# A change to a kernel

A Trainium2 kernel in Tile. Each change is traced through the code before it is run; then its result is given, and at the end why.

## The inputs

From the reference program:

~~~python
D_MODEL = 1024
BATCH = 1
SEQ = 256
DEPTH = 2
CHUNK = 64
Q_BLOCK = 128
N_MIXERS = 3
N_HEADS = 16
HEAD_DIM = D_MODEL // N_HEADS
INNER = N_HEADS * HEAD_DIM
IDX_HEADS = 8
IDX_DIM = 64
TOPK_MAX = 256
DIFF_HEADS = N_HEADS // 2
DIFF_DIM = HEAD_DIM
ROPE_THETA = 10000.0
LN_EPS = 1e-5
RMS_EPS = 1e-5
ALPHA = (2.0 * DEPTH) ** 0.25
BETA = (8.0 * DEPTH) ** -0.25
A_IN = 4 * INNER + IDX_HEADS * IDX_DIM + IDX_HEADS + IDX_DIM
B_IN = 4 * INNER
C_IN = 4 * INNER
N_MEM = 256
GRID_W = 64
EPS = 1e-6
FOURIER_GROUPS = 4
FOURIER_GROUP_DIM = D_MODEL // 8
FOURIER_WIDTH = FOURIER_GROUPS * FOURIER_GROUP_DIM
NA_HEADS = 4
NA_HEAD_DIM = D_MODEL // 8
NA_WIDTH = NA_HEADS * NA_HEAD_DIM
NA_KH = 8
NA_KW = 16
AB_IN_WIDTH = FOURIER_WIDTH + 3 * NA_WIDTH
AB_OUT_WIDTH = FOURIER_WIDTH + NA_WIDTH
CONV_WIDTH = 3
XA_HEADS = 4
XA_HEAD_DIM = D_MODEL // XA_HEADS
D_FF = 2 * D_MODEL
N_EVEN = (DEPTH + 1) // 2
N_ODD = DEPTH // 2
_drawn_inputs = setup_inputs
def setup_inputs(seed=0):
    out = dict(first_inputs(seed))
    for name, value in second_inputs(seed + 1).items():
        if name != "x":
            out[name + "_2"] = value
    return out
def setup_inputs(seed=0):
    import zlib
    import numpy as np
    out = dict(_drawn_inputs(seed))
    spreads = {}
    factors = {'rpb_2': 8.0, 'xa_norm_g_2': 3.354, 'ffn_conv_b_2': 3.534}
    for name, (base, spread) in spreads.items():
        noise = np.random.default_rng([zlib.crc32(name.encode()), seed]).standard_normal(out[name].shape)
        drawn = base * np.exp(spread * noise) if base else spread * noise
        out[name] = __import__('jax').numpy.asarray(drawn.astype(out[name].dtype))
    for name, factor in factors.items():
        out[name] = (out[name] * factor).astype(out[name].dtype)
    return out
~~~

## The kernel

This version passes the check below. Parts that the changes do not touch are left out, as marked.

~~~python
from contextlib import ExitStack
import numpy as np
import concourse.bass as bass
import concourse.tile as tile
from concourse import mybir
from concourse._compat import with_exitstack
F32 = mybir.dt.float32
F32R = mybir.dt.float32r
AF = mybir.ActivationFunctionType
OP = mybir.AluOpType
AX = mybir.AxisListType
S = 256
D = 1024
KT = D // 128
HEADS = 16
ALPHA = 4.0 ** 0.25
NEG = -1e30
OUT_OF_REACH = -3.0e38
TAKEN = -3.3e38
COLS = {}
_n = 0
for _name, _w in (("mem", 8), ("mix0", 8), ("mix1", 8), ("xa0", 8), ("xa1", 8), ("ffn0", 8), ("ffn1", 8),
# ... lines 23 to 25 left out
N_COLS = _n
@with_exitstack
def kernel_body(ctx: ExitStack, tc: tile.TileContext, I, out, dbg=None):
    nc = tc.nc
    V, A, T, G = nc.vector, nc.scalar, nc.tensor, nc.gpsimd
    const = ctx.enter_context(tc.tile_pool(name="const", bufs=1))
    hpool = ctx.enter_context(tc.tile_pool(name="hpool", bufs=1))
    big = ctx.enter_context(tc.tile_pool(name="big", bufs=11))
    wrp = ctx.enter_context(tc.tile_pool(name="wrp", bufs=4))
    whp = ctx.enter_context(tc.tile_pool(name="whp", bufs=5))
    wlp = ctx.enter_context(tc.tile_pool(name="wlp", bufs=5))
    sm = ctx.enter_context(tc.tile_pool(name="sm", bufs=3))
    tiny = ctx.enter_context(tc.tile_pool(name="tiny", bufs=6))
    psum = ctx.enter_context(tc.tile_pool(name="psum", bufs=1, space=bass.MemoryType.PSUM))
    ctx.enter_context(tc.manual_schedule(engines={mybir.EngineType.PE}))
    def b8(name, shape, dt=F32):
        return big.tile(shape, dt, tag="b8", name=name)
    def ps_proj(shape):
        return psum.tile(shape, F32, tag="pj", name="pj", bufs=4)
    def ps_logit(shape):
        return psum.tile(shape, F32, tag="lg", name="lg", bufs=2)
    def ps_trans(shape):
        return psum.tile(shape, F32, tag="tp", name="tp", bufs=1)
    def ps_out(shape):
        return psum.tile(shape, F32, tag="po", name="po", bufs=1)
    def s1(name, shape, dt=F32):
        return sm.tile(shape, dt, tag="s1", name=name, bufs=3)
    def s15(name, shape, dt=F32):
        return sm.tile(shape, dt, tag="s15", name=name, bufs=6)
    def s2(name, shape, dt=F32):
        return sm.tile(shape, dt, tag="s2", name=name, bufs=6)
    def s25(name, shape, dt=F32):
        return sm.tile(shape, dt, tag="s25", name=name, bufs=2)
    h = hpool.tile([128, 2, D], F32, name="h")
# ... lines 60 to 62 left out
    ident = const.tile([128, 128], F32, name="ident")
    nc.scalar.dma_start(ident, I["ident"])
    rope = const.tile([128, 2, 2, 2, 32], F32, name="rope")
    nc.scalar.dma_start(rope, I["rope"].rearrange("(t p) a b c -> p t a b c", p=128))
    cols = const.tile([128, N_COLS], F32, name="cols")
    nc.scalar.dma_start(cols, I["cols"])
    bmask = const.tile([128, 128], F32, name="bmask")
    nc.scalar.dma_start(bmask, I["bmask"])
    half = const.tile([128, 1], F32, name="half")
    V.memset(half, -0.5)
    ones = const.tile([128, 256], F32, name="ones")
    V.memset(ones, 1.0)
    def col(name, i):
        o, w = COLS[name]
        return cols[:, o + i:o + i + 1]
    def wview(name):
        return I[name].rearrange("(k p) n -> p k n", p=128)
    def weight(src):
        p, k, n = src.shape
        raw = wrp.tile([128, k, n], F32, tag="wr", name="wr")
        nc.sync.dma_start(raw, src)
        step = k // 2
        hs, ls = [], []
        for a in range(0, k, step):
            hi = whp.tile([128, step, n], F32R, tag="wh", name="wh")
            lo = wlp.tile([128, step, n], F32R, tag="wl", name="wl")
            A.activation(hi, raw[:, a:a + step], AF.Copy)
            V.tensor_tensor(lo, raw[:, a:a + step], hi.bitcast(F32), OP.subtract)
            hs.append(hi)
            ls.append(lo)
        every = slice(None)
        return (lambda i, cs=every: hs[i // step][:, i % step, cs]), (lambda i, cs=every: ls[i // step][:, i % step, cs])
    def split(hi, lo, src):
        A.activation(hi, src, AF.Copy)
        V.tensor_tensor(lo, src, hi.bitcast(F32), OP.subtract)
    def run(units):
        for u in units:
            u[1]()
    def weave(main, side):
        total = sum(u[0] for u in main)
        seen, done, j = set(), 0.0, 0
        n = len(side)
        for u in main:
            u[1]()
            done += u[0]
            if len(u) > 2:
                seen.add(u[2])
            while j < n and done * (n + 1) >= (j + 1) * total and (side[j][1] is None or side[j][1] in seen):
                side[j][0]()
                j += 1
        while j < n:
            side[j][0]()
            j += 1
    def label(units, name):
        c, f = units[-1][:2]
        units[-1] = (c, f, name)
        return units
    def proj_t(wsrc, n0, xT, evac):
        xh, xl = xT
        st = {}
        us = []
        def begin():
            st["w"] = weight(wsrc[:, :, n0:n0 + 256])
            st["ps"] = ps_proj([128, 2, 256])
        def part(f, ks, lo):
            fs = slice(f * 128, f * 128 + 128)
            (wh, wl), ps = st["w"], st["ps"]
            for k in ks:
                if lo:
                    T.matmul(ps[:, f], wl(k, fs), xh[:, k], start=False, stop=(k == KT - 1))
                else:
                    T.matmul(ps[:, f], wh(k, fs), xh[:, k], start=(k == 0), stop=False)
                    T.matmul(ps[:, f], wh(k, fs), xl[:, k], start=False, stop=False)
        def unit(i):
            f, j = divmod(i, 3)
            def go():
                if i == 0:
                    begin()
                part(f, range(KT) if j == 2 else range(4 * j, 4 * j + 4), j == 2)
                if i == 5:
                    evac(st["ps"])
            return go
        return [(870, unit(i)) for i in range(6)]
    def proj_x(wsrc, pieces, xT, evac, kc=4):
        xh, xl = xT
        c0, c1 = pieces[0][0], pieces[-1][1]
        st = {}
        us = []
        def unit(k0, t, pi):
            a, b = pieces[pi]
            cs = slice(a - c0, b - c0)
            ts = slice(t * 128, t * 128 + 128)
            def go():
                if t == 0 and pi == 0:
                    if k0 == 0:
                        st["b"] = [[ps_proj([128, d - c]) for (c, d) in pieces] for _ in range(2)]
                    st["w"] = weight(wsrc[:, k0:k0 + kc, c0:c1])
                wh, wl = st["w"]
                o = st["b"][t][pi]
                for k in range(kc):
                    T.matmul(o, xh[:, k0 + k, ts], wh(k, cs), start=(k0 + k == 0), stop=False)
                    T.matmul(o, xl[:, k0 + k, ts], wh(k, cs), start=False, stop=False)
                for k in range(kc):
                    T.matmul(o, xh[:, k0 + k, ts], wl(k, cs), start=False, stop=(k0 + k == KT - 1))
                if k0 + kc == KT and pi == len(pieces) - 1:
                    evac(t, st["b"][t])
            return (3 * kc * (b - a) * 0.422, go)
        return [unit(k0, t, pi) for k0 in range(0, KT, kc) for t in range(2) for pi in range(len(pieces))]
    def proj_out(wname, xT, groups):
        w = wview(wname)
        xh, xl = xT
        st = {"b": {}, "w": {}}
        res = []
        for gi, k0 in enumerate(groups):
            first, end = gi == 0, gi == len(groups) - 1
            order = [(t, c) for t in range(2) for c in range(2)] if end else [(t, c) for c in range(2) for t in range(2)]
            def unit(t, c, lo, k0=k0, first=first, end=end, gi=gi):
                ts = slice(t * 128, t * 128 + 128)
                def go():
                    if t == 0 and not lo:
                        st["w"][c] = weight(w[:, k0:k0 + 4, c * 512:c * 512 + 512])
                    if first and not lo:
                        st["b"][t, c] = ps_proj([128, 512])
                    wh, wl = st["w"][c]
                    o = st["b"][t, c]
                    for k in range(4):
                        if lo:
                            T.matmul(o, xh(k0 + k, ts), wl(k), start=False, stop=(end and k == 3))
                        else:
                            T.matmul(o, xh(k0 + k, ts), wh(k), start=(first and k == 0), stop=False)
                            T.matmul(o, xl(k0 + k, ts), wh(k), start=False, stop=False)
                return (860 if lo else 1720, go)
            res.append([unit(t, c, lo) for t, c in order for lo in (False, True)])
        return res, st["b"]
    def power(var):
        r = tiny.tile([128, 1], F32, name="rstd")
        G.tensor_tensor(r, var, half, OP.pow)
        return r
    def sumsq(src, ssq, c):
        junk = s2("junk", [128, 512])
        A.activation(junk, src[:, c * 512:c * 512 + 512], AF.Square, scale=1.0 / 32.0, accum_out=ssq[:, c:c + 1])
    def rms_r(ssq):
        v = tiny.tile([128, 1], F32, name="ms")
        V.tensor_scalar(v, ssq[:, 0:1], ssq[:, 1:2], 1e-6, op0=OP.add, op1=OP.add)
        return power(v)
    def trans_half(xT, s, t, q, gname):
        xh, xl = xT
        ts = slice(t * 128, t * 128 + 128)
        ps = ps_logit([128, 4, 128])
        for i in range(4):
            k = 4 * q + i
            T.transpose(ps[:, i], s[:, k * 128:k * 128 + 128], ident)
        if gname is None:
            ks = slice(4 * q, 4 * q + 4)
            split(xh[:, ks, ts], xl[:, ks, ts], ps)
        else:
            for i in range(4):
                k = 4 * q + i
                A.activation(xh[:, k, ts], ps[:, i], AF.Copy, scale=col(gname, k))
                V.scalar_tensor_tensor(xl[:, k, ts], ps[:, i], col(gname, k), xh[:, k, ts].bitcast(F32),
                                       op0=OP.mult, op1=OP.subtract)
    def new_xT():
        return b8("xh", [128, KT, 256], F32R), b8("xl", [128, KT, 256], F32R)
    def add_rms(bank, t, gname=None):
        ssq = tiny.tile([128, 2], F32, name="ssq")
        for c in range(2):
            cs = slice(c * 512, c * 512 + 512)
            V.tensor_tensor(h[:, t, cs], bank[t, c], h[:, t, cs], OP.add)
            sumsq(h[:, t], ssq, c)
        return rms_r(ssq)
    def scaled(dst, src, r):
        for c in range(2):
            cs = slice(c * 512, c * 512 + 512)
            V.tensor_scalar(dst[:, cs], src[:, cs], r, None, op0=OP.mult)
        return dst
    def add_ln(bank, t, layer, gb):
        st = tiny.tile([128, 2, 6], F32, name="bnst")
# ... lines 240 to 243 left out
        mv = tiny.tile([128, 2], F32, name="mv")
        V.bn_aggr(mv, st)
        ve = tiny.tile([128, 1], F32, name="ms")
        V.tensor_scalar(ve, mv[:, 1:2], 1e-5, None, op0=OP.add)
        r = power(ve)
        for c in range(2):
            cs = slice(c * 512, c * 512 + 512)
            V.tensor_scalar(h[:, t, cs], h[:, t, cs], mv[:, 0:1], r, op0=OP.subtract, op1=OP.mult)
            V.tensor_tensor(h[:, t, cs], h[:, t, cs], gb[:, 0, cs], OP.mult)
            V.tensor_tensor(h[:, t, cs], h[:, t, cs], gb[:, 1, cs], OP.add)
    def ln_params(layer):
        gb = b8("lngb", [128, 2, D])
        for i, nm in enumerate(("ln_g", "ln_b")):
            src = I[nm]
            nc.scalar.dma_start(gb[:, i], bass.AP(tensor=src.tensor, offset=src.offset + layer * D, ap=[[0, 128], [1, D]]))
        return gb
    def boundary(last, bank, gname, fill, ln=None):
        xT = new_xT()
        gb = ln_params(ln) if ln is not None else None
        xn = b8("xn", [128, 2, D]) if gname is not None else None
        src = {}
        def norm(t):
            if ln is not None:
                add_ln(bank, t, ln, gb)
                if gname is None:
                    src[t] = h[:, t]
                    return
                ssq = tiny.tile([128, 2], F32, name="ssq")
                for c in range(2):
                    sumsq(h[:, t], ssq, c)
                r = rms_r(ssq)
            else:
                r = add_rms(bank, t)
            src[t] = scaled(xn[:, t], h[:, t], r)
        run(last[:4])
        norm(0)
        run(last[4:])
        norm(1)
        n = len(fill)
        cut = (2 * n + 2) // 3
        a, b = fill[:cut // 3], fill[cut // 3:cut]
        run(a)
        for q in range(2):
            trans_half(xT, src[0], 0, q, gname)
        run(b)
        for q in range(2):
            trans_half(xT, src[1], 1, q, gname)
        run(fill[cut:])
        return xT
    def dump(n):
        if dbg is not None and dbg == n:
            nc.sync.dma_start(out.rearrange("(t p) d -> p t d", p=128), h)
            return True
        return False
    KV = {}
    def memory():
        mem = b8("mem", [128, 2, D])
        nc.sync.dma_start(mem, I["mem"].rearrange("(t p) d -> p t d", p=128))
        xT = KV["m"] = (b8("mh", [128, KT, 256], F32R), b8("ml", [128, KT, 256], F32R))
        us = []
        for t in range(2):
            ssq = tiny.tile([128, 2], F32, name="ssq")
# ... lines 306 to 311 left out
    def kv_units(layer):
        w = wview(f"xa_wkv{layer}")
        def lazily(us, part, nm, shape):
            f = us[0][1]
            def first():
                KV[layer, part] = b8(nm, shape)
                f()
            us[0] = (us[0][0], first)
            return us
        us = []
        for i in range(4):
            def evac(ps, i=i):
                A.activation(KV[layer, "k"][:, 2 * i:2 * i + 2], ps, AF.Copy)
# ... lines 325 to 328 left out
            def evac(t, bk, i=i):
                A.activation(KV[layer, "v"][:, t, i * 512:i * 512 + 512], bk[0], AF.Copy)
# ... lines 331 to 334 left out
    def fill(us):
        got, res = 0, []
        while filler and got < us * 1000:
            res += filler.pop(0)
            got = sum(u[0] for u in res)
        return res
    def rotate(dst, ps, t, nh):
        v = ps.rearrange("p (h a d) -> p h a d", a=2, d=32)
        tmp = s2("ropet", [128, nh, 2, 32])
        c = rope[:, t, 0][:, None].to_broadcast([128, nh, 2, 32])
        s = rope[:, t, 1][:, None].to_broadcast([128, nh, 2, 32])
        d = dst.rearrange("p (h a d) -> p h a d", a=2, d=32)
        V.tensor_tensor(d, v, c, OP.mult)
        V.tensor_tensor(tmp, v[:, :, ::-1], s, OP.mult)
        V.tensor_tensor(d, d, tmp, OP.add)
    def heads_T(dstT, f0, src, t, nf):
        ps = ps_trans([128, nf, 128])
        for i in range(nf):
            T.transpose(ps[:, i], src[:, i * 128:i * 128 + 128], ident)
        A.activation(dstT[:, f0:f0 + nf, t * 128:t * 128 + 128], ps, AF.Copy)
    SEGS = ((0, 0, 128), (1, 128, 256))
    def head_steps(weights_of, qT, kT, v, sg, gate, oh, ol):
        st = {}
        def logits(hd):
            pb, f = (hd % 2) * 64, hd // 2
            ps = ps_logit([128, 384])
            T.matmul(ps[:, 0:128], qT[pb:pb + 64, f, 0:128], kT[pb:pb + 64, f, 0:128], start=True, stop=True)
            T.matmul(ps[:, 128:384], qT[pb:pb + 64, f, 128:256], kT[pb:pb + 64, f, 0:256], start=True, stop=True)
            st["P", hd] = weights_of(ps)
        def trans(hd):
            P = st.pop(("P", hd))
            pt_ps = ps_trans([128, 384])
            for i in range(3):
                T.transpose(pt_ps[:, i * 128:i * 128 + 128], P[:, i * 128:i * 128 + 128], ident)
            pt = st["pt", hd] = s15("pt", [128, 384])
            A.activation(pt, pt_ps, AF.Copy)
        def values(hd):
            pt = st.pop(("pt", hd))
            if hd % 2 == 0:
                st["po"] = ps_out([128, 256])
            po = st["po"]
            pb, f = (hd % 2) * 64, hd // 2
            hs = slice(hd * 64, hd * 64 + 64)
            T.matmul(po[pb:pb + 64, 0:256], v[:, 0, hs], pt[:, 0:256], start=True, stop=False)
            T.matmul(po[pb:pb + 64, 128:256], v[:, 1, hs], pt[:, 256:384], start=False, stop=True)
            if hd % 2 == 1:
                og = s1("og", [128, 256])
                if gate == 1.0:
                    V.tensor_tensor(og, po, sg[:, f], OP.mult)
                else:
                    V.scalar_tensor_tensor(og, po, gate, sg[:, f], op0=OP.mult, op1=OP.mult)
                split(oh[:, f], ol[:, f], og)
        return logits, trans, values
    def pipeline(steps, heads, after, after_v):
        logits, trans, values = steps
        res = []
        for i in range(heads + 1):
            if i < heads:
                res.append((lambda i=i: logits(i), after(i)))
            if i > 0:
                res.append((lambda i=i: trans(i - 1), None))
                res.append((lambda i=i: values(i - 1), after_v(i - 1)))
        return res
    def layer_a(xT):
        w = wview("w_in_a")
        qiT = b8("qiT", [128, 4, 256])
        kiT = s1("kiT", [128, 256])
        wi = const.tile([128, 2, 8], F32, name="wi")
        irots = {}
        def idx_evac(t, bk):
            raw = s25("iraw", [128, 584])
            A.activation(raw[:, :292], bk[0], AF.Copy)
            A.activation(raw[:, 292:], bk[1], AF.Copy)
            V.tensor_scalar(wi[:, t], raw[:, 512:520], 8.0 ** -0.5, None, op0=OP.mult)
            rot = irots[t] = s25("irot", [128, 640])
            rotate(rot[:, :512], raw[:, :512], t, 8)
            rotate(rot[:, 512:576], raw[:, 520:584], t, 1)
            V.tensor_copy(rot[:, 576:640], rot[:, 512:576])
        def idx_T(t):
            heads_T(qiT, 0, irots[t][:, :512], t, 4)
            heads_T(kiT[:, None], 0, irots[t][:, 512:640], t, 1)
        mask = const.tile([128, 384], F32, name="amask")
        acc = mask
        def score(hd):
            pb, f = (hd % 2) * 64, hd // 2
            ps = ps_logit([128, 384])
            for t, o, n in SEGS:
                T.matmul(ps[:, o:o + n], qiT[pb:pb + 64, f, t * 128:t * 128 + 128], kiT[pb:pb + 64, 0:n], start=True, stop=True)
            rel = s15("lgs", [128, 384])
            A.activation(rel, ps, AF.Relu, scale=0.125)
            for t, o, n in SEGS:
                if hd == 0:
                    V.tensor_scalar(acc[:, o:o + n], rel[:, o:o + n], wi[:, t, 0:1], None, op0=OP.mult)
                else:
                    V.scalar_tensor_tensor(acc[:, o:o + n], rel[:, o:o + n], wi[:, t, hd:hd + 1], acc[:, o:o + n],
                                           op0=OP.mult, op1=OP.add)
            if hd == 7:
                V.memset(acc[0:64, 64:128], OUT_OF_REACH)
                V.memset(acc[0:64, 128 + 192:128 + 256], OUT_OF_REACH)
                for r in range(8):
                    for t, o, n in SEGS:
                        m8 = tiny.tile([128, 8], F32, name="m8")
                        V.max(m8, acc[:, o:o + n])
                        V.match_replace(acc[:, o:o + n], m8, acc[:, o:o + n], TAKEN)
                V.tensor_scalar(mask, acc, TAKEN, NEG, op0=OP.is_gt, op1=OP.mult)
        qT = b8("qT", [128, KT, 256])
        kT = b8("kT", [128, KT, 256])
        v = b8("v", [128, 2, D])
        sg = b8("sg", [128, KT, 256])
        oh = b8("oh", [128, KT, 256], F32R)
        ol = b8("ol", [128, KT, 256], F32R)
        rots = {}
        def qk_half(nm, base, c):
            def evac(t, bk):
                rot = rots[nm, c, t] = s2("rot", [128, 512])
                rotate(rot, bk[0], t, 8)
            return proj_x(w, [(base + c * 512, base + c * 512 + 512)], xT, evac)
        def qk_T(nm, c, units):
            dst = qT if nm == "q" else kT
            tr = [(440, lambda t=t: heads_T(dst, 4 * c, rots.pop((nm, c, t)), t, 4)) for t in range(2)]
            return units[:2] + [tr[0]] + units[2:3] + [tr[1] + ((nm, c),)] + units[3:]
        def v_half(c):
            def evac(t, bk):
                A.activation(v[:, t, c * 512:c * 512 + 512], bk[0], AF.Copy)
            return proj_x(w, [(2048 + c * 512, 2048 + c * 512 + 512)], xT, evac)
        def g_piece(i):
            def evac(ps):
                e = s2("sige", [128, 2, 256])
                A.activation(e, ps, AF.Tanh, scale=0.5)
                V.scalar_tensor_tensor(sg[:, 2 * i:2 * i + 2], e, 1.0, ps, op0=OP.add, op1=OP.mult)
            return label(proj_t(w, 3072 + i * 256, xT, evac), ("g", i))
        def weights_of(ps):
            lg = s15("lgs", [128, 384])
            mx = tiny.tile([128, 2], F32, name="mx")
            for t, o, n in SEGS:
                V.tensor_tensor_reduce(out=lg[:, o:o + n], in0=ps[:, o:o + n], in1=mask[:, o:o + n], scale=1.0,
                                       scalar=-3e38, op0=OP.add, op1=OP.max, accum_out=mx[:, t:t + 1])
            nm = tiny.tile([128, 2], F32, name="nm")
            V.tensor_scalar(nm, mx, -0.125, None, op0=OP.mult)
            P = s15("P", [128, 384])
            sums = tiny.tile([128, 2], F32, name="sums")
            for t, o, n in SEGS:
                A.activation(P[:, o:o + n], lg[:, o:o + n], AF.Exp, bias=nm[:, t:t + 1], scale=0.125,
                             accum_out=sums[:, t:t + 1])
            rec = tiny.tile([128, 2], F32, name="rec")
            V.reciprocal(rec, sums)
            for t, o, n in SEGS:
                V.tensor_scalar(P[:, o:o + n], P[:, o:o + n], rec[:, t:t + 1], None, op0=OP.mult)
            return P
        run(proj_x(w, [(4096, 4388), (4388, 4680)], xT, idx_evac, kc=2))
        side = [(lambda t=t: idx_T(t), None) for t in range(2)] + [(lambda i=i: score(i), None) for i in range(8)]
        weave(qk_half("k", 1024, 0) + qk_T("k", 0, qk_half("q", 0, 0)), side)
        groups, bank = proj_out("w_out_a", (lambda k, ts: oh[:, k, ts], lambda k, ts: ol[:, k, ts]), (0, 4))
        side = pipeline(head_steps(weights_of, qT, kT, v, sg, 0.5, oh, ol), HEADS,
                        lambda i: ("q", i // 8), lambda i: ("g", i // 4))
        main = (qk_T("q", 0, v_half(0)) + g_piece(0) + g_piece(1) + qk_half("k", 1024, 1) + qk_T("k", 1, qk_half("q", 0, 1))
                + qk_T("q", 1, v_half(1)) + g_piece(2) + g_piece(3) + groups[0])
        weave(main, side)
        return groups[1], bank
    def layer_b(xT):
        w = wview("w_in_b")
        qT = b8("qT", [128, KT, 256])
        kT = b8("kT", [128, KT, 256])
        v = b8("v", [128, 2, D])
        sg = b8("sg", [128, KT, 256])
        oh = b8("oh", [128, KT, 256], F32R)
        ol = b8("ol", [128, KT, 256], F32R)
        segs = ((0, 128, 0), (128, 256, 129))
        def qk_piece(nm, i):
            dst, base = (qT, 0) if nm == "q" else (kT, 1024)
            def evac(ps):
                A.activation(dst[:, 2 * i:2 * i + 2], ps, AF.Copy)
            return label(proj_t(w, base + i * 256, xT, evac), (nm, i))
        def v_half(c):
            def evac(t, bk):
                A.activation(v[:, t, c * 512:c * 512 + 512], bk[0], AF.Copy)
            return proj_x(w, [(2048 + c * 512, 2048 + c * 512 + 512)], xT, evac)
        def g_piece(i):
            def evac(ps):
                e = s2("sige", [128, 2, 256])
                A.activation(e, ps, AF.Sigmoid)
                V.tensor_tensor(sg[:, 2 * i:2 * i + 2], ps, e, OP.mult)
            return label(proj_t(w, 3072 + i * 256, xT, evac), ("g", i))
        def weights_of(ps):
            for o in (0, 256):
                V.tensor_tensor(ps[:, o:o + 128], ps[:, o:o + 128], bmask, OP.add)
            beta = s15("P", [128, 384])
            u = s15("lgs", [128, 384])
            A.activation(u, ps, AF.Sigmoid, scale=-0.125)
            A.activation(beta, ps, AF.Sigmoid, scale=0.125)
            st = s15("st", [128, 386])
            V.memset(st[:, 128:386:257], 1.0)
            for o, n, so in segs:
                V.tensor_tensor_scan(st[:, so:so + n][:, ::-1], u[:, o:o + n][:, ::-1], ones[:, :n], 1.0, OP.mult, OP.mult)
            for o, n, so in segs:
                V.tensor_tensor(beta[:, o:o + n], beta[:, o:o + n], st[:, so + 1:so + 1 + n], OP.mult)
            return beta
        run(qk_piece("k", 0) + qk_piece("q", 0))
        groups, bank = proj_out("w_out_b", (lambda k, ts: oh[:, k, ts], lambda k, ts: ol[:, k, ts]), (0, 4))
        side = pipeline(head_steps(weights_of, qT, kT, v, sg, 1.0, oh, ol), HEADS,
                        lambda i: ("q", i // 4) if i >= 4 else None, lambda i: ("g", i // 4))
        main = v_half(0)
        main += qk_piece("k", 1) + qk_piece("q", 1) + g_piece(0) + g_piece(1)
        main += qk_piece("k", 2) + qk_piece("q", 2) + qk_piece("k", 3) + qk_piece("q", 3)
        main += v_half(1) + g_piece(2) + g_piece(3) + groups[0]
        weave(main, side)
        return groups[1], bank
    def softmax(ps, scale, bias=None):
        mx = tiny.tile([128, 2], F32, name="mx")
        if bias is not None:
            lg = s2("lg2", [128, 2, 256])
            V.scalar_tensor_tensor(lg, ps, scale, bias, op0=OP.mult, op1=OP.add)
            scale = 1.0
        else:
            lg = ps
        V.tensor_reduce(mx, lg, AX.X, OP.max)
        nm = tiny.tile([128, 2], F32, name="nm")
        V.tensor_scalar(nm, mx, -scale, None, op0=OP.mult)
        P = s2("P2", [128, 2, 256])
        sums = tiny.tile([128, 2], F32, name="sums")
        for t in range(2):
            A.activation(P[:, t], lg[:, t], AF.Exp, bias=nm[:, t:t + 1], scale=scale, accum_out=sums[:, t:t + 1])
        rec = tiny.tile([128, 2], F32, name="rec")
        V.reciprocal(rec, sums)
        for t in range(2):
            V.tensor_scalar(P[:, t], P[:, t], rec[:, t:t + 1], None, op0=OP.mult)
        return P
    def trans_P(P):
        pt_ps = ps_trans([128, 2, 256])
        for t in range(2):
            for k in range(2):
                T.transpose(pt_ps[:, k, t * 128:t * 128 + 128], P[:, t, k * 128:k * 128 + 128], ident)
        pt = s2("pt2", [128, 2, 256])
        A.activation(pt, pt_ps, AF.Copy)
        return pt
    def mix0(xT):
# ... lines 571 to 577 left out
        oh = b8("oh", [128, KT, 256], F32R)
        ol = b8("ol", [128, KT, 256], F32R)
        qk = b8("naqk", [128, 8, 256])
# ... lines 581 to 583 left out
        st = {}
        def qk_piece(i):
            def evac(ps):
                A.activation(qk[:, 2 * i:2 * i + 2], ps, AF.Copy)
            return label(proj_t(w, 512 + i * 256, xT, evac), ("qk", i))
        def z_piece(i):
            def evac(ps):
                A.activation(zf[:, 2 * i:2 * i + 2], ps, AF.Copy)
            return label(proj_t(w, i * 256, xT, evac), ("z", i))
        def v_all():
            def evac(t, bk):
                A.activation(v[:, t], bk[0], AF.Copy)
            return label(proj_x(w, [(1536, 2048)], xT, evac), "v")
        def logits(hd):
            ps = ps_logit([128, 2, 256])
            for t in range(2):
                T.matmul(ps[:, t], qk[:, hd, t * 128:t * 128 + 128], qk[:, 4 + hd], start=True, stop=True)
            st["P", hd] = softmax(ps, 128.0 ** -0.5, bias[:, hd])
        def trans(hd):
            st["pt", hd] = trans_P(st.pop(("P", hd)))
        def values(hd):
            pt = st.pop(("pt", hd))
            po = ps_out([128, 256])
            for k in range(2):
                T.matmul(po, v[:, k, hd * 128:hd * 128 + 128], pt[:, k], start=(k == 0), stop=(k == 1))
            og = s1("og", [128, 256])
            V.tensor_copy(og, po)
            split(oh[:, 4 + hd], ol[:, 4 + hd], og)
        def four1(g):
            z = st["z", g] = s2("zcs", [128, 2, 256])
            ps = ps_logit([128, 2, 256])
            for t in range(2):
                T.matmul(ps[:, t], zf[:, g, t * 128:t * 128 + 128], dft_d.rearrange("p a d -> p (a d)"), start=True, stop=True)
            A.activation(z, ps, AF.Copy)
        def four2(g):
            z = st.pop(("z", g))
            po = ps_out([128, 256])
            n = 0
            for t in range(2):
                for a in range(2):
                    T.matmul(po, z[:, t, a * 128:a * 128 + 128], dft_s[:, a, t], start=(n == 0), stop=(n == 3))
                    n += 1
            og = s1("og", [128, 256])
            V.tensor_scalar(og, po, float((256.0 * 128.0) ** -0.5), None, op0=OP.mult)
            split(oh[:, g], ol[:, g], og)
        groups, bank = proj_out("w_out_ab", (lambda k, ts: oh[:, k, ts], lambda k, ts: ol[:, k, ts]), (4, 0))
        run(qk_piece(0) + qk_piece(2))
        na = pipeline((logits, trans, values), 4, lambda i: ("qk", 3) if i >= 2 else None, lambda i: "v")
        side = na + [(lambda: four1(0), ("z", 1)), (lambda: four1(1), None), (lambda: four2(0), None), (lambda: four1(2), None),
                     (lambda: four2(1), None), (lambda: four1(3), None), (lambda: four2(2), None), (lambda: four2(3), None)]
        weave(v_all() + qk_piece(1) + qk_piece(3) + z_piece(0) + z_piece(1) + groups[0], side)
        return groups[1], bank
    def conv3(dst, src, w0, w1, w2, b=None):
        if b is None:
            V.tensor_scalar(dst, src, w1, None, op0=OP.mult)
        else:
            V.tensor_scalar(dst, src, w1, b, op0=OP.mult, op1=OP.add)
        V.scalar_tensor_tensor(dst[:, 1:256], src[:, 0:255], w0, dst[:, 1:256], op0=OP.mult, op1=OP.add)
        V.scalar_tensor_tensor(dst[:, 0:255], src[:, 1:256], w2, dst[:, 0:255], op0=OP.mult, op1=OP.add)
    def mix1(xT):
        w = wview("w_in_c")
        oh = b8("oh", [128, KT, 256], F32R)
        ol = b8("ol", [128, KT, 256], F32R)
        for i in range(4):
            c = s2("gc", [128, 2, 256])
            y = s2("cy", [128, 2, 256])
            def gate_c(ps):
                A.activation(c, ps, AF.Copy)
            def conv(ps):
                V.tensor_tensor(c, ps, c, OP.mult)
                for j in range(2):
                    f = 2 * i + j
                    conv3(y[:, j], c[:, j], col("conv_c", f), col("conv_c", 8 + f), col("conv_c", 16 + f))
            def gate_b(ps):
                V.tensor_tensor(y, ps, y, OP.mult)
                split(oh[:, 2 * i:2 * i + 2], ol[:, 2 * i:2 * i + 2], y)
            run(proj_t(w, 1024 + i * 256, xT, gate_c) + proj_t(w, 2048 + i * 256, xT, conv) + proj_t(w, i * 256, xT, gate_b))
        groups, bank = proj_out("w_out_c", (lambda k, ts: oh[:, k, ts], lambda k, ts: ol[:, k, ts]), (0, 4))
        run(groups[0])
        return groups[1], bank
    def cross(layer, xT):
        w = wview(f"xa_wq{layer}")
        kT, v = KV[layer, "k"], KV[layer, "v"]
        qT = b8("qT", [128, KT, 256])
        oh = b8("oh", [128, KT, 256], F32R)
        ol = b8("ol", [128, KT, 256], F32R)
        st = {}
        def q_piece(hd):
            def evac(ps):
                A.activation(qT[:, 2 * hd:2 * hd + 2], ps, AF.Copy)
            return label(proj_t(w, hd * 256, xT, evac), hd)
        def logits(hd):
            ps = ps_logit([128, 2, 256])
            for t in range(2):
                for k in range(2):
                    T.matmul(ps[:, t], qT[:, 2 * hd + k, t * 128:t * 128 + 128], kT[:, 2 * hd + k], start=(k == 0), stop=(k == 1))
            st["P", hd] = softmax(ps, 1.0 / 16.0)
        def trans(hd):
            st["pt", hd] = trans_P(st.pop(("P", hd)))
        def values(hd):
            pt = st.pop(("pt", hd))
            po = ps_out([128, 2, 256])
            for j in range(2):
                for k in range(2):
                    T.matmul(po[:, j], v[:, k, hd * 256 + j * 128:hd * 256 + j * 128 + 128], pt[:, k], start=(k == 0), stop=(k == 1))
            og = s2("og2", [128, 2, 256])
            V.tensor_copy(og, po)
            split(oh[:, 2 * hd:2 * hd + 2], ol[:, 2 * hd:2 * hd + 2], og)
        groups, bank = proj_out(f"xa_wo{layer}", (lambda k, ts: oh[:, k, ts], lambda k, ts: ol[:, k, ts]), (0, 4))
        run(q_piece(0))
        side = pipeline((logits, trans, values), 4, lambda i: i if i > 0 else None, lambda i: None)
        weave(q_piece(1) + q_piece(2) + q_piece(3) + groups[0], side)
        return groups[1], bank
    def ffn(layer, xT):
        w = wview(f"ffn_w_up{layer}")
        hid = [[b8("hh", [128, KT, 256], F32R), b8("hl", [128, KT, 256], F32R)] for _ in range(2)]
        for i in range(8):
            y = s2("cy", [128, 2, 256])
            def conv(ps):
                for j in range(2):
                    f = 2 * i + j
                    conv3(y[:, j], ps[:, j], col(f"conv_w{layer}", f), col(f"conv_w{layer}", 16 + f),
                          col(f"conv_w{layer}", 32 + f), col(f"conv_b{layer}", f))
                A.activation(y, y, AF.Gelu)
            def gate(ps):
                V.tensor_tensor(y, ps, y, OP.mult)
                hh, hl = hid[i // 4]
                s = slice(2 * i % 8, 2 * i % 8 + 2)
                split(hh[:, s], hl[:, s], y)
            run(proj_t(w, 2048 + i * 256, xT, conv) + proj_t(w, i * 256, xT, gate))
        groups, bank = proj_out(f"ffn_w_down{layer}",
                                (lambda k, ts: hid[k // 8][0][:, k % 8, ts], lambda k, ts: hid[k // 8][1][:, k % 8, ts]),
                                (0, 4, 8, 12))
        for g in groups[:-1]:
            run(g)
        return groups[-1], bank
    def final(last, bank):
        fg = b8("fg", [128, D])
        src = I["final_g"]
        nc.scalar.dma_start(fg, bass.AP(tensor=src.tensor, offset=src.offset, ap=[[0, 128], [1, D]]))
        o = out.rearrange("(t p) d -> p t d", p=128)
        ys = b8("ys", [128, 2, D])
        for t in range(2):
            run(last[4 * t:4 * t + 4])
            r = add_rms(bank, t)
            for c in range(2):
                cs = slice(c * 512, c * 512 + 512)
                V.scalar_tensor_tensor(ys[:, t, cs], h[:, t, cs], r, fg[:, cs], op0=OP.mult, op1=OP.mult)
                nc.sync.dma_start(o[:, t, cs], ys[:, t, cs])
    xT = new_xT()
    for t in range(2):
        for q in range(2):
            trans_half(xT, h[:, t], t, q, None)
    last, bank = layer_a(xT)
    for f in memory():
        f()
    filler.extend(kv_units(0))
    xT = boundary(last, bank, None, fill(10), ln=0)
    if dump(1):
        return
    last, bank = layer_b(xT)
    xT = boundary(last, bank, "mix0", fill(10), ln=1)
    if dump(2):
        return
    last, bank = mix0(xT)
    xT = boundary(last, bank, "xa0", fill(99))
    if dump(3):
        return
    last, bank = cross(0, xT)
    filler.extend(kv_units(1))
    xT = boundary(last, bank, "ffn0", fill(12))
    if dump(4):
        return
    last, bank = ffn(0, xT)
# ... lines 758 to 760 left out
    last, bank = mix1(xT)
# ... lines 762 to 764 left out
    last, bank = cross(1, xT)
# ... lines 766 to 768 left out
    last, bank = ffn(1, xT)
# ... lines 770 to 810 left out
def kernel(**inputs):
    import concourse.bacc as _bacc
    from concourse.bass_utils import run_bass_kernel_spmd as _run
    nc = _bacc.Bacc("TRN2", target_bir_lowering=False, num_devices=1)
    arrays = {f"in_{k}_dram": v for k, v in _arrays(inputs).items()}
    ins = {k[3:-5]: nc.dram_tensor(k, v.shape, mybir.dt.from_np(v.dtype), kind="ExternalInput").ap()
           for k, v in arrays.items()}
    out = nc.dram_tensor("out_0_dram", (S, D), F32, kind="ExternalOutput").ap()
    with tile.TileContext(nc) as tc:
        kernel_body(tc, ins, out)
    r = _run(nc, [arrays], core_ids=[0])
    return r.results[0]["out_0_dram"].reshape(1, S, D)
~~~

## The check

Each version is built for the chip and then run in the instruction-level simulator with its race detector on. The run must end, and the outputs must be finite and agree with the reference within bounds. A version can fail by a data race, a semaphore race, a deadlock, NaN or inf, wrong values, a read of memory that it has not written, or a refusal by the build. The simulator fills memory that was never written with NaN and refuses most reads of bytes that still belong to an earlier tile. Tile gives a tile its slot at its first write; tiles of one tag take their slots in the order in which the code first writes them, while other ready work may be reordered; a deadlock over slots is found when the kernel is built.

## Change 1, to the kernel above

~~~diff
--- before.py
+++ after.py
@@ -98,21 +98,55 @@
     def run(units):
         for u in units:
             u[1]()
-    def weave(main, side):
-        total = sum(u[0] for u in main)
-        seen, done, j = set(), 0.0, 0
-        n = len(side)
+    def weave(main, jobs, pace=0, window=2):
+        now, seen = 0.0, {}
+        pos = [0] * len(jobs)
+        ready = [0.0] * len(jobs)
+        last0 = -1e9
+        n = len(jobs)
+        def due(j, force):
+            i = pos[j]
+            if i == len(jobs[j]) or (j and pos[j - 1] <= i and pos[j - 1] < len(jobs[j - 1])):
+                return None
+            if i == 0 and j >= window and pos[j - window] < 2 and len(jobs[j - window]) > 1:
+                return None
+            f, c, d, lab = jobs[j][i]
+            if lab is not None and lab not in seen:
+                return None
+            r = ready[j] + d
+            if lab is not None:
+                r = max(r, seen[lab] + 1500)
+            if i == 0:
+                r = max(r, last0 + pace)
+            return r
+        def step(force=False):
+            nonlocal now, last0
+            best = None
+            for j in range(n):
+                r = due(j, force)
+                if r is not None and (force or r <= now):
+                    key = (r,) if force else (-pos[j], r)
+                    if best is None or key < best[0]:
+                        best = (key, j, r)
+            if best is None:
+                return False
+            _, j, r = best
+            f, c, d, lab = jobs[j][pos[j]]
+            f()
+            if pos[j] == 0:
+                last0 = max(now, r if force else now)
+            now = max(now, r) + c
+            pos[j] += 1
+            ready[j] = now
+            return True
         for u in main:
             u[1]()
-            done += u[0]
+            now += u[0]
             if len(u) > 2:
-                seen.add(u[2])
-            while j < n and done * (n + 1) >= (j + 1) * total and (side[j][1] is None or side[j][1] in seen):
-                side[j][0]()
-                j += 1
-        while j < n:
-            side[j][0]()
-            j += 1
+                seen[u[2]] = now
+            step()
+        while step(True):
+            pass
     def label(units, name):
         c, f = units[-1][:2]
         units[-1] = (c, f, name)
@@ -148,26 +182,28 @@
         c0, c1 = pieces[0][0], pieces[-1][1]
         st = {}
         us = []
-        def unit(k0, t, pi):
+        def unit(k0, t, pi, j):
             a, b = pieces[pi]
             cs = slice(a - c0, b - c0)
             ts = slice(t * 128, t * 128 + 128)
             def go():
-                if t == 0 and pi == 0:
+                if t == 0 and pi == 0 and j == 0:
                     if k0 == 0:
                         st["b"] = [[ps_proj([128, d - c]) for (c, d) in pieces] for _ in range(2)]
                     st["w"] = weight(wsrc[:, k0:k0 + kc, c0:c1])
                 wh, wl = st["w"]
                 o = st["b"][t][pi]
-                for k in range(kc):
-                    T.matmul(o, xh[:, k0 + k, ts], wh(k, cs), start=(k0 + k == 0), stop=False)
-                    T.matmul(o, xl[:, k0 + k, ts], wh(k, cs), start=False, stop=False)
-                for k in range(kc):
-                    T.matmul(o, xh[:, k0 + k, ts], wl(k, cs), start=False, stop=(k0 + k == KT - 1))
-                if k0 + kc == KT and pi == len(pieces) - 1:
+                hk = kc // 2
+                for k in range(kc) if j == 2 else range(j * hk, j * hk + hk):
+                    if j < 2:
+                        T.matmul(o, xh[:, k0 + k, ts], wh(k, cs), start=(k0 + k == 0), stop=False)
+                        T.matmul(o, xl[:, k0 + k, ts], wh(k, cs), start=False, stop=False)
+                    else:
+                        T.matmul(o, xh[:, k0 + k, ts], wl(k, cs), start=False, stop=(k0 + k == KT - 1))
+                if k0 + kc == KT and pi == len(pieces) - 1 and j == 2:
                     evac(t, st["b"][t])
-            return (3 * kc * (b - a) * 0.422, go)
-        return [unit(k0, t, pi) for k0 in range(0, KT, kc) for t in range(2) for pi in range(len(pieces))]
+            return (kc * (b - a) * 0.422, go)
+        return [unit(k0, t, pi, j) for k0 in range(0, KT, kc) for t in range(2) for pi in range(len(pieces)) for j in range(3)]
     def proj_out(wname, xT, groups):
         w = wview(wname)
         xh, xl = xT
@@ -176,23 +212,23 @@
         for gi, k0 in enumerate(groups):
             first, end = gi == 0, gi == len(groups) - 1
             order = [(t, c) for t in range(2) for c in range(2)] if end else [(t, c) for c in range(2) for t in range(2)]
-            def unit(t, c, lo, k0=k0, first=first, end=end, gi=gi):
+            def unit(t, c, j, k0=k0, first=first, end=end):
                 ts = slice(t * 128, t * 128 + 128)
                 def go():
-                    if t == 0 and not lo:
+                    if t == 0 and j == 0:
                         st["w"][c] = weight(w[:, k0:k0 + 4, c * 512:c * 512 + 512])
-                    if first and not lo:
+                    if first and j == 0:
                         st["b"][t, c] = ps_proj([128, 512])
                     wh, wl = st["w"][c]
                     o = st["b"][t, c]
-                    for k in range(4):
-                        if lo:
+                    for k in range(4) if j == 2 else range(2 * j, 2 * j + 2):
+                        if j == 2:
                             T.matmul(o, xh(k0 + k, ts), wl(k), start=False, stop=(end and k == 3))
                         else:
                             T.matmul(o, xh(k0 + k, ts), wh(k), start=(first and k == 0), stop=False)
                             T.matmul(o, xl(k0 + k, ts), wh(k), start=False, stop=False)
-                return (860 if lo else 1720, go)
-            res.append([unit(t, c, lo) for t, c in order for lo in (False, True)])
+                return (860, go)
+            res.append([unit(t, c, j) for t, c in order for j in range(3)])
         return res, st["b"]
     def power(var):
         r = tiny.tile([128, 1], F32, name="rstd")
@@ -275,9 +311,9 @@
             else:
                 r = add_rms(bank, t)
             src[t] = scaled(xn[:, t], h[:, t], r)
-        run(last[:4])
+        run(last[:6])
         norm(0)
-        run(last[4:])
+        run(last[6:])
         norm(1)
         n = len(fill)
         cut = (2 * n + 2) // 3
@@ -385,16 +421,10 @@
                     V.scalar_tensor_tensor(og, po, gate, sg[:, f], op0=OP.mult, op1=OP.mult)
                 split(oh[:, f], ol[:, f], og)
         return logits, trans, values
-    def pipeline(steps, heads, after, after_v):
+    def chains(steps, heads, after, after_v, costs, wait):
         logits, trans, values = steps
-        res = []
-        for i in range(heads + 1):
-            if i < heads:
-                res.append((lambda i=i: logits(i), after(i)))
-            if i > 0:
-                res.append((lambda i=i: trans(i - 1), None))
-                res.append((lambda i=i: values(i - 1), after_v(i - 1)))
-        return res
+        return [[(lambda i=i: logits(i), costs[0], 0, after(i)), (lambda i=i: trans(i), costs[1], wait, None),
+                 (lambda i=i: values(i), costs[2], 1700, after_v(i))] for i in range(heads)]
     def layer_a(xT):
         w = wview("w_in_a")
         qiT = b8("qiT", [128, 4, 256])
@@ -482,14 +512,14 @@
                 V.tensor_scalar(P[:, o:o + n], P[:, o:o + n], rec[:, t:t + 1], None, op0=OP.mult)
             return P
         run(proj_x(w, [(4096, 4388), (4388, 4680)], xT, idx_evac, kc=2))
-        side = [(lambda t=t: idx_T(t), None) for t in range(2)] + [(lambda i=i: score(i), None) for i in range(8)]
-        weave(qk_half("k", 1024, 0) + qk_T("k", 0, qk_half("q", 0, 0)), side)
+        jobs = [[(lambda t=t: idx_T(t), 550, 1800, None)] for t in range(2)] + [[(lambda i=i: score(i), 650, 1500 if i == 0 else 0, None)] for i in range(8)]
+        weave(qk_half("k", 1024, 0) + qk_T("k", 0, qk_half("q", 0, 0)), jobs)
         groups, bank = proj_out("w_out_a", (lambda k, ts: oh[:, k, ts], lambda k, ts: ol[:, k, ts]), (0, 4))
-        side = pipeline(head_steps(weights_of, qT, kT, v, sg, 0.5, oh, ol), HEADS,
-                        lambda i: ("q", i // 8), lambda i: ("g", i // 4))
+        jobs = chains(head_steps(weights_of, qT, kT, v, sg, 0.5, oh, ol), HEADS,
+                      lambda i: ("q", i // 8), lambda i: ("g", i // 4), (650, 330, 350), 5500)
         main = (qk_T("q", 0, v_half(0)) + g_piece(0) + g_piece(1) + qk_half("k", 1024, 1) + qk_T("k", 1, qk_half("q", 0, 1))
                 + qk_T("q", 1, v_half(1)) + g_piece(2) + g_piece(3) + groups[0])
-        weave(main, side)
+        weave(main, jobs, pace=4000)
         return groups[1], bank
     def layer_b(xT):
         w = wview("w_in_b")
@@ -499,7 +529,6 @@
         sg = b8("sg", [128, KT, 256])
         oh = b8("oh", [128, KT, 256], F32R)
         ol = b8("ol", [128, KT, 256], F32R)
-        segs = ((0, 128, 0), (128, 256, 129))
         def qk_piece(nm, i):
             dst, base = (qT, 0) if nm == "q" else (kT, 1024)
             def evac(ps):
@@ -522,22 +551,21 @@
             u = s15("lgs", [128, 384])
             A.activation(u, ps, AF.Sigmoid, scale=-0.125)
             A.activation(beta, ps, AF.Sigmoid, scale=0.125)
-            st = s15("st", [128, 386])
-            V.memset(st[:, 128:386:257], 1.0)
-            for o, n, so in segs:
-                V.tensor_tensor_scan(st[:, so:so + n][:, ::-1], u[:, o:o + n][:, ::-1], ones[:, :n], 1.0, OP.mult, OP.mult)
-            for o, n, so in segs:
-                V.tensor_tensor(beta[:, o:o + n], beta[:, o:o + n], st[:, so + 1:so + 1 + n], OP.mult)
+            for t, o, n in SEGS:
+                r = u[:, o:o + n][:, ::-1]
+                V.tensor_tensor_scan(r, r, ones[:, :n], 1.0, OP.mult, OP.mult)
+            for t, o, n in SEGS:
+                V.tensor_tensor(beta[:, o:o + n - 1], beta[:, o:o + n - 1], u[:, o + 1:o + n], OP.mult)
             return beta
         run(qk_piece("k", 0) + qk_piece("q", 0))
         groups, bank = proj_out("w_out_b", (lambda k, ts: oh[:, k, ts], lambda k, ts: ol[:, k, ts]), (0, 4))
-        side = pipeline(head_steps(weights_of, qT, kT, v, sg, 1.0, oh, ol), HEADS,
-                        lambda i: ("q", i // 4) if i >= 4 else None, lambda i: ("g", i // 4))
+        jobs = chains(head_steps(weights_of, qT, kT, v, sg, 1.0, oh, ol), HEADS,
+                      lambda i: ("q", i // 4) if i >= 4 else None, lambda i: ("g", i // 4), (650, 330, 350), 5500)
         main = v_half(0)
         main += qk_piece("k", 1) + qk_piece("q", 1) + g_piece(0) + g_piece(1)
         main += qk_piece("k", 2) + qk_piece("q", 2) + qk_piece("k", 3) + qk_piece("q", 3)
         main += v_half(1) + g_piece(2) + g_piece(3) + groups[0]
-        weave(main, side)
+        weave(main, jobs, pace=4000)
         return groups[1], bank
     def softmax(ps, scale, bias=None):
         mx = tiny.tile([128, 2], F32, name="mx")
@@ -628,10 +656,9 @@
             split(oh[:, g], ol[:, g], og)
         groups, bank = proj_out("w_out_ab", (lambda k, ts: oh[:, k, ts], lambda k, ts: ol[:, k, ts]), (4, 0))
         run(qk_piece(0) + qk_piece(2))
-        na = pipeline((logits, trans, values), 4, lambda i: ("qk", 3) if i >= 2 else None, lambda i: "v")
-        side = na + [(lambda: four1(0), ("z", 1)), (lambda: four1(1), None), (lambda: four2(0), None), (lambda: four1(2), None),
-                     (lambda: four2(1), None), (lambda: four1(3), None), (lambda: four2(2), None), (lambda: four2(3), None)]
-        weave(v_all() + qk_piece(1) + qk_piece(3) + z_piece(0) + z_piece(1) + groups[0], side)
+        jobs = chains((logits, trans, values), 4, lambda i: ("qk", 3) if i >= 2 else None, lambda i: "v", (860, 440, 860), 5500)
+        fourier = [[(lambda g=g: four1(g), 860, 0, ("z", 1)), (lambda g=g: four2(g), 1720, 1500, None)] for g in range(4)]
+        weave(v_all() + qk_piece(1) + qk_piece(3) + z_piece(0) + z_piece(1) + groups[0], jobs + fourier)
         return groups[1], bank
     def conv3(dst, src, w0, w1, w2, b=None):
         if b is None:
@@ -691,8 +718,8 @@
             split(oh[:, 2 * hd:2 * hd + 2], ol[:, 2 * hd:2 * hd + 2], og)
         groups, bank = proj_out(f"xa_wo{layer}", (lambda k, ts: oh[:, k, ts], lambda k, ts: ol[:, k, ts]), (0, 4))
         run(q_piece(0))
-        side = pipeline((logits, trans, values), 4, lambda i: i if i > 0 else None, lambda i: None)
-        weave(q_piece(1) + q_piece(2) + q_piece(3) + groups[0], side)
+        jobs = chains((logits, trans, values), 4, lambda i: i if i > 0 else None, lambda i: None, (1720, 440, 1720), 5000)
+        weave(q_piece(1) + q_piece(2) + q_piece(3) + groups[0], jobs)
         return groups[1], bank
     def ffn(layer, xT):
         w = wview(f"ffn_w_up{layer}")
@@ -724,7 +751,7 @@
         o = out.rearrange("(t p) d -> p t d", p=128)
         ys = b8("ys", [128, 2, D])
         for t in range(2):
-            run(last[4 * t:4 * t + 4])
+            run(last[6 * t:6 * t + 6])
             r = add_rms(bank, t)
             for c in range(2):
                 cs = slice(c * 512, c * 512 + 512)
~~~

### Trace

1. The hunks in diff order.
 - `weave`: takes `jobs` (chains of steps) and a virtual clock in place of a flat `side` list.
 - `proj_x`: each unit is cut into j = 0, 1, 2. It touches tags `pj`, `wr`, `wh`, `wl`.
 - `proj_out`: also three units per (t, c), so 12 per group.
 - `boundary`: `last[:6]`, `last[6:]`.
 - `chains` replaces `pipeline`.
 - `layer_a`: two job lists, `pace=4000`.
 - `layer_b`: `segs` and `st` go, the scan runs in place in `u`, and chains are used.
 - `mix0`, `cross`: chains, plus Fourier jobs in `mix0`.
 - `final`: `last[6 * t:6 * t + 6]`.

2. `proj_x`, kc=4, hk=2. j=0 covers k 0,1 and j=1 covers k 2,3 with `wh`; j=2 covers k 0..3 with `wl`. `start` fires only at k0+k=0 (j=0) and `stop` only at k 7 (j=2). For the index projection kc=2 and hk=1, so j=0 takes k 0 and j=1 takes k 1. `weight` is called once per k0, at t=0, pi=0, j=0, before any use. `evac` fires at j=2 of the last piece, after both pieces of that t. Each bank gets one `start`, issued first, as the Trainium skill's PSUM page asks of an accumulation group.

3. `proj_out`: the end group is ordered (0,0),(0,1),(1,0),(1,1), three units each, so t=0 fills indices 0..5. `last[:6]` and `last[6 * t:...]` cut there exactly. The weights of c=0 and c=1 are kept for t=1: four `wh` tiles of five, as before. Closed.

4. `layer_b` arithmetic. The old `st` held 1.0 at columns 128 and 385, so the last key of each segment was multiplied by 1. The new code multiplies `beta[:, o:o + n - 1]` by `u[:, o + 1:o + n]` and leaves the last column alone: the same product. The scan's output and first input are the identical reversed pattern, so each element is read at the position it is then written to, and no unread element is overwritten. Operands are fp32 SBUF tiles starting at partition 0. Values hold.

5. Can `weave` drop a step? Step i of job j needs job j-1 past i or finished; step 0 needs job j-2 past its second step, unless that job has one step. The final `step(True)` loop ignores time but not labels, and every label is seen by the end of `main`. The lowest unfinished job is always eligible, so all jobs complete before `groups[1]`.

6. Does `groups[0]` read `oh` before the values write it?
 - `cross`: logits0 after unit 1, trans0 at 7, logits1 at 8, values0 at 9, trans1 at 12, values1 at 14. `groups[0]` starts at unit 19 and reads heads 0 and 1. Covered.
 - `mix0`: values0 and 1 at units 14 and 15; label ("qk",3) at 24; logits2 and 3 at 26 and 27; trans2 and 3 at 32 and 33; values2 and 3 at 34 and 35. `groups[0]` starts at 37 and reads `oh` 4..7. Covered, by one unit. The four Fourier writes finish in the forced loop, before `groups[1]`.
 - `layer_a`, `layer_b`: `groups[0]` needs heads 0..7, whose last label ("g",1) precedes it by dozens of units.

7. Slots of `s15` (6). The window limits logits by trans, not by values, and values wait for a ("g", ..) label. Do `pt` tiles pile up until PE, held to code order, blocks? The worst place is `layer_b`: v0 is units 1-12, k1 13-18, q1 19-24, g0 25-30, g1 31-36, k2 to q3 37-60, v1 61-72, g2 73-78, g3 79-84.

8. First stretch by the clock: logits0 at unit 1 (864), logits1 at 5, trans0 at 7, logits2 at 9, trans1 at 11, logits3 at 13, trans2 at 15, trans3 at 19. Four `pt` are held. Label ("q",1) comes at 24, logits4 at 26: six slots. logits5 at 30 wants a seventh, after `u` of head 4 is freed one short. values0 follows at unit 31, ahead of trans4, and frees `pt0` without needing head 5. values1..3 follow at 32..34. No cycle.

9. Second stretch: ("q",2) at unit 48, logits8 at 50, logits9 at 54, trans8 at 56, logits10 at 58, trans9 at 60, logits11 at 62, trans10 at 64, logits12 at 66, trans11 at 68, logits13 at 70, trans12 at 72, logits14 at 74, trans13 at 76, logits15 at 78. ("g",2) is seen at unit 78, near 84892, so values8 is due at 86392, and unit 79 ends near 86412. trans14 is due only at 86582, and a values step has the higher priority in `(-pos[j], r)`. Thus values8 to values11 run at units 79..82, before trans14.

10. The slots there. Before trans12: `pt8`..`pt11`, beta12, `u13`. trans12 frees beta12 for beta13; the multiply frees `u13` for `pt12`: full with `pt8`..`pt12`, beta13. trans13 frees beta13 for `u14`. beta14 then waits for `pt8`. Between there and values8, PE has g2's tail, logits15 and unit 79. logits15 needs one of two `lg` banks: head 14's is still held, head 13's was released when beta13 was written. trans13 needs the one `tp` bank, free once `pt12` was copied. values8 needs `pt8`, `v`, and `sg` from g2, none of them waiting on beta14. `pt8` is released, beta14 written, `u14` freed for `pt13`; values9..11 free three more for head 15. trans14 comes after. Heads 12..15 then hold at most four `pt`. The suspected cycle does not form.

11. `layer_a`: ("q",1) falls on the fifth unit of its run; nine v units and six g2 units follow. That is about 16 us with side work, so logits at 4 us pace and trans 5.5 us later leave at most three `pt` before values8. Heads 0..3 likewise. `kT` and `qT` of a half precede its label. Index jobs have one step each, so order is kept and `mask` is complete before the second `weave`.

12. `s2` in `mix0`: two held `pt2` before label "v", with `lg2` and `P2` already released. `cross` values carry no label. Six slots suffice.

13. `kv_units` is partly left out. The printed part only wraps the first unit and supplies `evac`, which finer units still call once per t.

14. Weighing: no hazard on memory was found, since Tile orders tile accesses. The riskiest place is head 14's `beta` in `layer_b`; it is closed by the due times in step 9, which put values8 ahead of trans14. The slot margin is thin but holds, so a pass is expected.

Verdict before the run: it passes the check (chance of passing: 80 in 100).

### Result

The version passed the check.

## Why change 1 passed

A near version deadlocked:

~~~text
DeadlockException: Deadlock detected!
Tile lngb_3398 (needed by I-3399, InstDMACopy from kernel.py::294) is waiting for a slot of tag 'b8' of pool 'big' (bufs=11); all of that tag's slots are held by kT_2039, kmT_1889, mh_1706, ml_1707, oh_2042, ol_2043, qT_2038, sg_2041, v_2040, xh_1782, xl_1783.
Tile st_3095 (needed by I-3096, InstMemset from kernel.py::556) is waiting for a slot of tag 's15' of pool 'sm' (bufs=6); all of that tag's slots are held by P_3091, lgs_3092, pt_2925, pt_2979, pt_3028, pt_3075.
[cut]
~~~

From that version to this one:

~~~diff
--- before.py
+++ after.py
@@ -530,5 +530,4 @@
         oh = b8("oh", [128, KT, 256], F32R)
         ol = b8("ol", [128, KT, 256], F32R)
-        segs = ((0, 128, 0), (128, 256, 129))
         def qk_piece(nm, i):
             dst, base = (qT, 0) if nm == "q" else (kT, 1024)
@@ -553,10 +552,9 @@
             A.activation(u, ps, AF.Sigmoid, scale=-0.125)
             A.activation(beta, ps, AF.Sigmoid, scale=0.125)
-            st = s15("st", [128, 386])
-            V.memset(st[:, 128:386:257], 1.0)
-            for o, n, so in segs:
-                V.tensor_tensor_scan(st[:, so:so + n][:, ::-1], u[:, o:o + n][:, ::-1], ones[:, :n], 1.0, OP.mult, OP.mult)
-            for o, n, so in segs:
-                V.tensor_tensor(beta[:, o:o + n], beta[:, o:o + n], st[:, so + 1:so + 1 + n], OP.mult)
+            for t, o, n in SEGS:
+                r = u[:, o:o + n][:, ::-1]
+                V.tensor_tensor_scan(r, r, ones[:, :n], 1.0, OP.mult, OP.mult)
+            for t, o, n in SEGS:
+                V.tensor_tensor(beta[:, o:o + n - 1], beta[:, o:o + n - 1], u[:, o + 1:o + n], OP.mult)
             return beta
         run(qk_piece("k", 0) + qk_piece("q", 0))
~~~

The place most likely to break is `layer_b`, in tag `s15` of six slots. `window` holds back logits until the trans step two heads earlier, not until its values step, and values wait for a `("g", i // 4)` label. Run by hand, the clock in `weave` puts trans8 to trans11 after units 56, 60, 64 and 68. Head 13's logits follow unit 70 and trans13 unit 76, but values8 only unit 79, since label ("g", 2) comes at unit 78. So four `pt` tiles are held when head 13 needs `beta` and `u`: six slots, all full.

The near version wanted a third tile for the head, `st = s15("st", [128, 386])`. Its message shows that count: the `st` tile waits while one `P`, one `lgs` and four `pt` hold the tag. The message names no head, but its four `pt` numbers all lie below `P_3091`, and only head 13 takes its tiles after pt11 with exactly pt8 to pt11 held, so head 13 is likely. There trans13, which needs the finished `beta`, comes before values8 in the hand-ordered TensorE stream, and only values8 frees a `pt`. The waiting `lngb` tile, whose tag is held by the tiles of `layer_b`, its input and the memory, is likely a consequence.

Here `V.tensor_tensor_scan(r, r, ones[:, :n], 1.0, OP.mult, OP.mult)` scans inside `u`, so two tiles suffice. Leaving out the last column equals the old multiplication by 1.0. The slot rule comes from the pool code and the message.

The trace in hindsight. Steps 7 to 10 decided it: six `s15` slots, four held `pt`, two tiles per head, and values8 placed before trans14. A recount gives the same units.

Step 6 is false in "The four Fourier writes finish in the forced loop". Label ("z", 1) is seen at unit 36, and the clock places four2(0) to four2(3) after units 40, 41, 44 and 45. All four are in the main loop during `groups[0]`, so the forced loop has nothing left there. The conclusion stands, since `groups[0]` reads `oh` 4 to 7 and the writes still precede `groups[1]`.

Step 10 says that values8 needs `sg`, which is not so: `values` reads `sg` only for odd heads, so first in values9. Its conclusion is unchanged.

Step 13 rests on left-out lines of `kv_units`. The pass settles the slot doubts of steps 10 to 12 for the build; no chip run is shown.

To carry over. When a new issue order lets tiles of a tag pile up until a later label, count the held tiles plus every tile the next head takes from that tag. Then, if the count exceeds the slots, check that the steps freeing enough of the held tiles come before the step that needs the new one.
